# A change to a kernel

A Trainium2 kernel in raw Bass. Each change is traced through the code before it is run; then its result is given, and at the end why.

## The inputs

From the reference program:

~~~python
D_MODEL = 1024
BATCH = 1
SEQ = 512
DEPTH = 1
DIFF_HEADS = 4
DIFF_QK_DIM = 64
DIFF_V_DIM = 2 * DIFF_QK_DIM
DIFF_WIDTH = DIFF_HEADS * DIFF_V_DIM
MOBA_HEADS = 8
MOBA_HEAD_DIM = 64
MOBA_WIDTH = MOBA_HEADS * MOBA_HEAD_DIM
MOBA_BLOCK = 256
MOBA_TOPK = 3
MOBA_Q_CHUNK = 16
MIX_WIDTH = DIFF_WIDTH + MOBA_WIDTH
IN_WIDTH = 4 * DIFF_WIDTH + 4 * MOBA_WIDTH
N_BUCKETS = 32
MAX_DISTANCE = 128
N_BIAS_HEADS = DIFF_HEADS + MOBA_HEADS
Q_BLOCK = 128
NORM_EPS = 1e-6
SUBLN_EPS = 1e-5
NEG = -1e30
kernel_name = "hymba_diff_moba_hybrid"
_drawn_inputs = setup_inputs
def setup_inputs(seed: int = 0) -> dict:
    key = jax.random.key(seed)
    ks = jax.random.split(key, 8)
    x = jax.random.normal(ks[0], (BATCH, SEQ, D_MODEL), jnp.float32)
    norm_pre_g = 1.0 + 0.02 * jax.random.normal(ks[1], (DEPTH, D_MODEL), jnp.float32)
    w_in = jax.random.normal(ks[2], (DEPTH, D_MODEL, IN_WIDTH), jnp.float32) * D_MODEL ** -0.5
    diff_lambda = 0.1 * jax.random.normal(ks[3], (DEPTH, 4, DIFF_QK_DIM), jnp.float32)
    diff_subln_g = 1.0 + 0.02 * jax.random.normal(ks[4], (DEPTH, DIFF_V_DIM), jnp.float32)
    w_out = jax.random.normal(ks[5], (DEPTH, MIX_WIDTH, D_MODEL), jnp.float32) * MIX_WIDTH ** -0.5
    norm_post_g = 1.0 + 0.02 * jax.random.normal(ks[6], (DEPTH, D_MODEL), jnp.float32)
    rel_bias = 0.2 * jax.random.normal(ks[7], (N_BUCKETS, N_BIAS_HEADS), jnp.float32)
    return {"x": x, "norm_pre_g": norm_pre_g, "w_in": w_in, "diff_lambda": diff_lambda,
            "diff_subln_g": diff_subln_g, "w_out": w_out, "norm_post_g": norm_post_g,
            "rel_bias": rel_bias}
def setup_inputs(seed=0):
    import zlib
    import numpy as np
    out = dict(_drawn_inputs(seed))
    spreads = {}
    factors = {'diff_lambda': 8.0, 'diff_subln_g': 4.119, 'norm_post_g': 3.88}
    for name, (base, spread) in spreads.items():
        noise = np.random.default_rng([zlib.crc32(name.encode()), seed]).standard_normal(out[name].shape)
        drawn = base * np.exp(spread * noise) if base else spread * noise
        out[name] = __import__('jax').numpy.asarray(drawn.astype(out[name].dtype))
    for name, factor in factors.items():
        out[name] = (out[name] * factor).astype(out[name].dtype)
    return out
~~~

## The kernel

This version passes the check below. Parts that the changes do not touch are left out, as marked.

~~~python
import math
from contextlib import ExitStack
import concourse.bass as bass
from concourse import mybir
def bass_hymba_diff_moba_layer(
    nc: bass.Bass,
    x: bass.AP,
    norm_pre_g: bass.AP,
    w_in: bass.AP,
    diff_lambda: bass.AP,
    diff_subln_g: bass.AP,
    w_out: bass.AP,
    norm_post_g: bass.AP,
    rel_bias: bass.AP,
    out: bass.AP,
):
# ... lines 17 to 20 left out
    P = 128
    SEQ, DM = x.shape[1], x.shape[2]
    TILES = SEQ // P
    KT = DM // P
    WIDTH = SEQ
    DH = 64
    CHUNKS = WIDTH // P
    DIFF_HEADS = 4
    HEADS = rel_bias.shape[1]
    BUCKETS = rel_bias.shape[0]
    MAX_DISTANCE = 128
    NORM_EPS, SUBLN_EPS = 1e-6, 1e-5
    LAMBDA_INIT = 0.8 - 0.6 * math.exp(-0.3 * 0)
    MASKED = -3e38
    W_SCALE = 64.0
    Q_SCALE = DH ** -0.5 / W_SCALE
    U_SCALE = 1.0 / W_SCALE
# ... lines 38 to 83 stand in the diff
    x_v = x[0].rearrange("(t p) d -> t p d", p=P)
    out_v = out[0].rearrange("(t p) d -> t p d", p=P)
    w_in_v = w_in[0].rearrange("(k p) n -> p k n", p=P)
# ... lines 87 to 93 stand in the diff
            return b
        return next(n for n in range(exact, SEQ + 1)
                    if n == SEQ or min(exact + int(math.log(n / exact) / math.log(MAX_DISTANCE / exact)
                                                   * (BUCKETS - exact)), BUCKETS - 1) >= b)
    ctx = ExitStack()
    with ctx:
        def sb(name, shape, dt=fp32):
            return ctx.enter_context(nc.sbuf_tensor(name, shape, dt))
        def sem(name):
            return ctx.enter_context(nc.semaphore(name))
# ... lines 104 to 109 left out
        y_sb = area[:, 2 * DM:4 * DM].rearrange("p (b d) -> p b d", b=2)
        stage = sb("stage", [P, 4, 2 * WIDTH])
        w_hi = sb("w_hi", [P, 3, KT, WIDTH], fp16)
        w_lo = sb("w_lo", [P, 3, KT, WIDTH], fp16)
        q_hi = sb("q_hi", [P, 2 * CHUNKS, SEQ], fp16)
        q_lo = sb("q_lo", [P, 2 * CHUNKS, SEQ], fp16)
        k_hi = sb("k_hi", [P, 2 * CHUNKS, SEQ], fp16)
        k_lo = sb("k_lo", [P, 2 * CHUNKS, SEQ], fp16)
        at = [q[:, 0:CHUNKS, :].rearrange("p c (e s) -> p (c e) s", s=P) for q in (q_hi, q_lo)]
        a_halves = [k_hi[:, 2 * b:2 * b + 2, :].rearrange("p c s -> p (c s)") for b in range(2)]
        v_hi = sb("v_hi", [P, TILES, 2 * WIDTH], fp16)
        v_lo = sb("v_lo", [P, TILES, 2 * WIDTH], fp16)
        gates = sb("gates", [P, 2, TILES, WIDTH])
        strips = sb("strips", [P, HEADS, SEQ])
        pt = sb("pt", [P, 2, 4 * TILES, P], fp16)
        g_row = sb("g_row", [P, DM])
        g_rows = g_row[0:KT, 0:P]
        g_cols = sb("g_cols", [P, KT])
        subln = sb("subln", [P, 2 * DH])
        tanh_sb = strips[:, 0:2, :]
        heads_out = sb("heads_out", [P, WIDTH])
        junk = sb("junk", [P, DM], fp16)
        ident = sb("ident", [P, P])
        negmax = sb("negmax", [P, NSTEP, 2])
        sums = sb("sums", [P, NSTEP, 2])
        rsums = sb("rsums", [P, NSTEP, 2])
        ratio = sb("ratio", [P, HALF])
        lam_in = sb("lam_in", [P, 4, DH])
        lam_dot = sb("lam_dot", [P, 2])
        lam_exp = sb("lam_exp", [P, 2])
        neglam = sb("neglam", [P, 1])
        minus_half = sb("minus_half", [P, 4])
        x_sq = sb("x_sq", [P, TILES])
# ... lines 143 to 151 stand in the diff
        y_rstd = sb("y_rstd", [P, TILES])
        bias_area = gates[0:HEADS, 0, :, :].rearrange("p t n -> p (t n)")
        row_sb = bias_area[:, 0:ROW]
        rel_t = bias_area[:, ROW:ROW + BUCKETS]
        unit_ps = ctx.enter_context(nc.psum_tensor("unit_ps", [P, 2, 512], fp32))
        score_ps = ctx.enter_context(nc.psum_tensor("score_ps", [P, 4, 512], fp32))
        o_ps = ctx.enter_context(nc.psum_tensor("o_ps", [P, 2, 512], fp32))
# ... lines 159 to 165 left out
        gpre_loaded = sem("gpre_loaded")
        g_turned = sem("g_turned")
        g_scaled = sem("g_scaled")
        gpost_loaded = sem("gpost_loaded")
# ... lines 170 to 176 stand in the diff
        stored_last = sem("stored_last")
        split_hi = sem("split_hi")
        split_lo = sem("split_lo")
        consts_ready = sem("consts_ready")
        ident_zero = sem("ident_zero")
        x_squared = sem("x_squared")
# ... lines 183 to 188 left out
        unit_done = sem("unit_done")
# ... lines 190 to 198 left out
        exp_done = sem("exp_done")
        rsum_ready = sem("rsum_ready")
        ratio_ready = sem("ratio_ready")
# ... lines 202 to 207 left out
        o_freed = sem("o_freed")
        sub_squared = sem("sub_squared")
        sub_mean = sem("sub_mean")
        sub_rstd_ready = sem("sub_rstd_ready")
        sub_scaled = sem("sub_scaled")
        gate_silu = sem("gate_silu")
        diff_gated = sem("diff_gated")
        gated = sem("gated")
        a_hi_ready = sem("a_hi_ready")
        a_split = sem("a_split")
        a_turned = [sem(f"a_turned{i}") for i in range(2)]
# ... lines 219 to 223 left out
        y_ready = sem("y_ready")
        diff_normed = sem("diff_normed")
        block = ctx.enter_context(nc.Block())
        @block.sync
        def _(sp):
            def load_quarter(n):
                if n >= 4:
                    sp.wait_ge(split_lo, n - 3)
                g, k = n // 4, 2 * (n % 4)
                if g < len(GROUPS):
                    col = GROUPS[g][2]
                    src = w_in_v[:, k:k + 2, col:col + WIDTH]
                else:
                    col = (g - len(GROUPS)) * WIDTH
                    src = w_out_v[:, k:k + 2, col:col + WIDTH]
                sp.dma_start(stage[:, n % 4, :].rearrange("p (k n) -> p k n", k=2), src)\
                    .then_inc(w_loaded[n % 4], 16)
            def turn_probs(i):
                n = p_blocks(i)
                if i >= 2:
                    sp.wait_ge(values_done, i - 1)
                sp.wait_ge(p_split, i + 1)
                sp.dma_start_transpose(pt[:, i % 2, 0:2 * n, :], p_halves[:, i % 2, 0:2 * n * P])\
# ... lines 247 to 259 stand in the diff
            load_x(0)
            sp.dma_start(g_rows[:, :], norm_pre_g[0].rearrange("(k p) -> k p", p=P)).then_inc(gpre_loaded, 16)
            load_quarter(0)
            load_quarter(1)
            load_x(1)
            load_quarter(2)
            load_quarter(3)
            load_x(2)
            load_x(3)
            with nc.allow_non_contiguous_dma(reason="32 x 12 table, transposed once"):
# ... lines 270 to 287 stand in the diff
                for t, half in TURN_SLOT.get(j, []):
                    turn_a(t, half)
                for n in SPLIT_IN_SLOT[j]:
                    if n + 4 < QUARTERS:
                        load_quarter(n + 4)
                if j in XRES_SLOT:
                    t = XRES_SLOT[j]
                    sp.wait_ge(split_lo, QUARTERS)
# ... lines 296 to 309 stand in the diff
            nc.gpsimd.memset(ident[:, :], 0.0).then_inc(ident_zero, 1)
            nc.gpsimd.memset(minus_half[:, :], -0.5).then_inc(consts_ready, 1)
            pool.wait_ge(ident_zero, 1)
            nc.gpsimd.affine_select(out=ident[:, :], in_=ident[:, :], compare_op=ALU.not_equal, fill=1.0,
                                    base=0, pattern=[[-1, P]], channel_multiplier=1).then_inc(consts_ready, 1)
            pool.wait_ge(consts_ready, 2)
            for t in range(TILES):
# ... lines 317 to 321 left out
                else:
                    nc.gpsimd.tensor_scalar(x_ms[:, t:t + 1], x_sq[:, t:t + 1], NORM_EPS, 1.0,
                                            ALU.add, ALU.mult).then_inc(x_mean, 1)
                pool.wait_ge(x_mean, t + 1)
                nc.gpsimd.tensor_tensor(x_rstd[:, t:t + 1], x_ms[:, t:t + 1], minus_half[:, 0:1],
# ... lines 327 to 329 left out
            for b in range(BUCKETS):
                lo = first_distance(b)
                hi = first_distance(b + 1) if b + 1 < BUCKETS else SEQ + 1
                last = nc.gpsimd.tensor_copy(row_sb[:, P - 1 + lo:P - 1 + hi],
                                             rel_t[:, b:b + 1].to_broadcast([HEADS, hi - lo]))
                if b == BUCKETS - 1:
# ... lines 336 to 356 stand in the diff
                pool.wait_ge(y_part_ready, i + 1)
                pool.wait_ge(y_squared, 2 * (i + 1))
                nc.gpsimd.tensor_tensor(y_ms[:, t:t + 1], y_sq[:, t, 1:2], y_part[:, t:t + 1],
                                        ALU.add).then_inc(y_mean, 1)
                pool.wait_ge(y_mean, i + 1)
                nc.gpsimd.tensor_tensor(y_rstd[:, t:t + 1], y_ms[:, t:t + 1], minus_half[:, 0:1],
                                        ALU.pow).then_inc(y_rstd_ready, 1)
        @block.tensor
        def _(pe):
# ... lines 366 to 374 left out
            def warm_up(n):
                for _ in range(n):
                    nc.tensor.matmul(unit_ps[:, 1, 0:P], ident[:, :], ident[:, :], start=True, stop=True)
            def unit_quarter(u, q):
                kind, half, i, g = unit_of(u)
                bank = unit_ps[:, u % 2, :]
                if q == 0:
                    if u >= IN_UNITS + 2:
                        pe.wait_ge(y_weighted, u - 1 - IN_UNITS)
                    elif u >= 2:
                        pe.wait_ge(unit_freed, u - 1)
# ... lines 386 to 392 stand in the diff
                for k in (2 * q, 2 * q + 1):
                    wh, wl = w_hi[:, g % 3, k, :], w_lo[:, g % 3, k, :]
                    if kind in "qk":
                        cols = slice(i * P, (i + 1) * P)
                        terms = [(wh[:, cols], ht[:, 0, k, :]), (wh[:, cols], ht[:, 1, k, :]),
                                 (wl[:, cols], ht[:, 0, k, :])]
                    elif kind == "y":
                        ah, al = (at[i % 2][:, 8 * (k // 4) + 4 * h + k % 4, :] for h in range(2))
                        terms = [(ah, wh), (ah, wl), (al, wh)]
                    else:
                        rows = slice(i * P, (i + 1) * P)
                        hh, hl = ht[:, 0, k, rows], ht[:, 1, k, rows]
                        terms = [(hh, wh), (hh, wl), (hl, wh)]
                    for n, (a, b) in enumerate(terms):
                        last = nc.tensor.matmul(bank, a, b, start=(k == 0 and n == 0),
                                                stop=(k == KT - 1 and n == 2))
                if q == 3:
                    last.then_inc(unit_done, 1)
            def scores(i):
                r, t, c = STEPS[i]
                ch, n = r * CHUNKS + c, (t + 1) * P
                pe.wait_ge(unit_freed, UNIT["q", r, c] + 1)
                pe.wait_ge(unit_freed, UNIT["k", r, c] + 1)
                if i >= 2:
                    pe.wait_ge(logits_ready, 2 * (i - 1))
                rows = slice(t * P, (t + 1) * P)
                for a, b, first, final in ((q_hi, k_hi, True, False), (q_hi, k_lo, False, False),
                                           (q_lo, k_hi, False, True)):
                    for m in range(2):
                        part = slice(m * DH, (m + 1) * DH)
                        last = nc.tensor.matmul(score_ps[:, 2 * (i % 2) + m, 0:n], a[part, ch, rows], b[part, ch, 0:n],
                                                start=first, stop=final)
                last.then_inc(score_ready, 1)
            def values(i):
                r, t, c = STEPS[i]
                o = i // 4
                if i % 4 == 0 and o >= 2:
                    pe.wait_ge(o_freed, o - 1)
                pe.wait_ge(unit_freed, UNIT["v", r, t] + 1)
# ... lines 432 to 439 stand in the diff
                        for n, (a, b) in enumerate(((ph, v_hi), (ph, v_lo), (pl, v_hi))):
                            last = nc.tensor.matmul(o_ps[:, o % 2, col:col + width], a, b[:, k, src],
                                                    start=(k == 0 and n == 0), stop=(k == t and n == 2))
# ... lines 443 to 446 left out
            nc.tensor.transpose(unit_ps[:, 0, 0:KT], g_rows[:, :], ident[0:KT, 0:KT]).then_inc(g_turned, 1)
# ... lines 448 to 451 left out
            for u in range(FIRST_UNITS):
                for q in range(4):
                    unit_quarter(u, q)
                    if (u, q) == (0, 1):
                        x_transposes(1)
# ... lines 457 to 467 stand in the diff
                    unit_quarter(u, q)
            for u, q in FILL_LAST:
                unit_quarter(u, q)
        @block.scalar
        def _(act):
            last_square = []
            def square(dst, src, done, count, scale=ROOT_MEAN):
                if last_square:
                    act.wait_ge(*last_square.pop())
                n = src.shape[-1]
                nc.scalar.activation(junk[:, 0:n], src, ACT.Square, scale=scale, accum_out=dst).then_inc(done, 1)
                last_square.append((done, count))
            def split(n):
# ... lines 481 to 487 stand in the diff
                        act.wait_ge(g_scaled, 1)
                    nc.scalar.activation(w_hi[:, g % 3, k, :], src[:, 0, :], ACT.Copy, scale=g_cols[:, k:k + 1])
                    nc.scalar.activation(w_hi[:, g % 3, k + 1, :], src[:, 1, :], ACT.Copy,
                                         scale=g_cols[:, k + 1:k + 2]).then_inc(split_hi, 1)
                else:
                    nc.scalar.activation(w_hi[:, g % 3, k:k + 2, :], src, ACT.Copy,
                                         scale=W_SCALE).then_inc(split_hi, 1)
            def unit(u):
                kind, r, i, g = unit_of(u)
                act.wait_ge(unit_done, u + 1)
                if kind == "y":
                    square(y_sq[:, i, r:r + 1], unit_ps[:, u % 2, :], y_squared, u - IN_UNITS + 1)
                    return
                src = unit_ps[:, u % 2, :]
# ... lines 502 to 509 stand in the diff
                                               scale=U_SCALE)
                elif kind == "q":
                    ins = nc.scalar.activation(q_hi[:, r * CHUNKS + i, :], src, ACT.Copy, scale=Q_SCALE)
                else:
                    ins = nc.scalar.activation(k_hi[:, r * CHUNKS + i, :], src, ACT.Copy, scale=U_SCALE)
                ins.then_inc(unit_read, 1)
            def x_hi(t, part=0):
                act.wait_ge(xt_ready, x_count(t, part))
                dst, src = x_part(t, part)
                nc.scalar.activation(dst[:, 0], src, ACT.Copy).then_inc(ht_hi_ready, 1)
            def exps(i):
                r, t, c = STEPS[i]
                n = (t + 1) * P
                for m in range(2):
# ... lines 524 to 530 stand in the diff
                if i >= 2:
                    act.wait_ge(p_turned[i % 2], 16 * (i // 2))
                if r == 0:
                    act.wait_ge(combined, i + 1)
                else:
                    act.wait_ge(exp_done, 2 * (i + 1))
                hi = p_halves[:, i % 2, 0:p_blocks(i) * P].rearrange("p (m n) -> p m n", m=1 + r)
                nc.scalar.activation(hi, probs[:, i % 2, 0:1 + r, 0:n], ACT.Copy).then_inc(p_hi_ready, 1)
            def a_hi(t, half):
# ... lines 540 to 546 stand in the diff
                act.wait_ge(x_loaded[t], 16)
                square(x_sq[:, t:t + 1], x_sb[:, t, 0:DM // X_PARTS[t]], x_squared, t + 1)
            x_square(0)
# ... lines 550 to 559 left out
            for u in range(FIRST_UNITS):
                if u + 2 < TILES:
                    x_hi(u + 2)
                for n in SPLIT_AT_UNIT[u]:
# ... lines 564 to 568 left out
            for j in range(SLOTS):
                if j >= 1 and j <= NSTEP:
                    p_hi(j - 1)
                if j < NSTEP:
                    exps(j)
                for t, half in TURN_SLOT.get(j, []):
                    a_hi(t, half)
                for n in SPLIT_IN_SLOT[j]:
# ... lines 577 to 589 stand in the diff
        def _(dve):
            def split(n):
                g, k = n // 4, 2 * (n % 4)
                dve.wait_ge(split_hi, n + 1)
                src = stage[:, n % 4, :].rearrange("p (k n) -> p k n", k=2)
                if g < len(GROUPS):
                    nc.vector.scalar_tensor_tensor(w_lo[:, g % 3, k, :], src[:, 0, :], g_cols[:, k:k + 1],
                                                   w_hi[:, g % 3, k, :], ALU.mult, ALU.subtract)
                    nc.vector.scalar_tensor_tensor(w_lo[:, g % 3, k + 1, :], src[:, 1, :],
                                                   g_cols[:, k + 1:k + 2], w_hi[:, g % 3, k + 1, :], ALU.mult,
                                                   ALU.subtract).then_inc(split_lo, 1)
                else:
                    nc.vector.scalar_tensor_tensor(w_lo[:, g % 3, k:k + 2, :], src, W_SCALE,
                                                   w_hi[:, g % 3, k:k + 2, :], ALU.mult,
                                                   ALU.subtract).then_inc(split_lo, 1)
            def unit(u):
                kind, r, i, g = unit_of(u)
                src = unit_ps[:, u % 2, :]
                if kind == "y":
# ... lines 609 to 615 stand in the diff
                        .then_inc(y_weighted, 1)
                    return
                dve.wait_ge(unit_read, u + 1)
                if kind == "g" and r == 0:
# ... lines 620 to 626 stand in the diff
                if kind == "g":
                    ins = nc.vector.scalar_tensor_tensor(gates[:, r, i, :], tanh_sb[:, u % 2, :], 1.0, src,
                                                         ALU.add, ALU.mult)
                else:
                    if kind == "v":
                        hi, lo = (a[:, i, r * WIDTH:(r + 1) * WIDTH] for a in (v_hi, v_lo))
                    elif kind == "q":
                        hi, lo = (a[:, r * CHUNKS + i, :] for a in (q_hi, q_lo))
                    else:
                        hi, lo = (a[:, r * CHUNKS + i, :] for a in (k_hi, k_lo))
                    ins = nc.vector.scalar_tensor_tensor(lo, src, Q_SCALE if kind == "q" else U_SCALE, hi,
                                                         ALU.mult, ALU.subtract)
                ins.then_inc(unit_freed, 1)
            def x_norm(t, part=0):
                dve.wait_ge(x_rstd_ready, t + 1)
                n = DM // X_PARTS[t]
                cols = slice(part * n, (part + 1) * n)
                nc.vector.tensor_scalar(x_sb[:, t, cols], x_sb[:, t, cols], x_rstd[:, t:t + 1], 1.0,
                                        ALU.mult, ALU.mult).then_inc(xs_ready, 1)
            def x_lo(t, part=0):
                dve.wait_ge(ht_hi_ready, x_count(t, part))
                dst, src = x_part(t, part)
                nc.vector.tensor_tensor(dst[:, 1], src, dst[:, 0], ALU.subtract).then_inc(ht_ready, 1)
            def logits(i):
                r, t, c = STEPS[i]
                n = (t + 1) * P
                if i >= 2:
# ... lines 654 to 659 stand in the diff
                                                   in1=strips[:, h, 0:n][:, ::-1], scale=-1.0, scalar=-MASKED,
                                                   op0=ALU.add, op1=ALU.min,
                                                   accum_out=negmax[:, i, m:m + 1]).then_inc(logits_ready, 1)
            def normalizers(i):
# ... lines 664 to 676 stand in the diff
                                                   ALU.add).then_inc(combined, 1)
            def p_lo(i):
                r, t, c = STEPS[i]
                n = (t + 1) * P
                dve.wait_ge(p_hi_ready, i + 1)
                hi, lo = (p_halves[:, i % 2, h * p_blocks(i) * P:(h + 1) * p_blocks(i) * P]
                          .rearrange("p (m n) -> p m n", m=1 + r) for h in range(2))
                nc.vector.tensor_tensor(lo, probs[:, i % 2, 0:1 + r, 0:n], hi, ALU.subtract)\
# ... lines 685 to 720 stand in the diff
                                                   y_rstd[:, t:t + 1], stage[:, t, cols], ALU.mult,
                                                   ALU.add).then_inc(y_ready, 1)
            dve.wait_ge(x_loaded[0], 16)
            nc.vector.tensor_tensor_reduce(out=heads_out[:, :], in0=x_sb[:, 0, DM // 2:], in1=x_sb[:, 0, DM // 2:],
                                           scale=1.0 / DM, scalar=NORM_EPS, op0=ALU.mult, op1=ALU.add,
                                           accum_out=x_half_sq[:, :]).then_inc(x_half_squared, 1)
            dve.wait_ge(g_turned, 1)
            nc.vector.tensor_scalar(g_cols[:, :], unit_ps[:, 0, 0:KT], W_SCALE, 1.0, ALU.mult,
                                    ALU.mult).then_inc(g_scaled, 1)
# ... lines 730 to 744 left out
            for i in range(2):
                nc.vector.tensor_tensor_reduce(out=heads_out[:, i * DH:(i + 1) * DH], in0=lam_in[:, 2 * i, :],
                                               in1=lam_in[:, 2 * i + 1, :], scale=1.0, scalar=0.0,
                                               op0=ALU.mult, op1=ALU.add,
                                               accum_out=lam_dot[:, i:i + 1]).then_inc(lam_dots, 1)
            for u in range(FIRST_UNITS):
                if u + 2 < TILES:
                    x_lo(u + 2)
                for n in SPLIT_AT_UNIT[u]:
                    split(n)
                unit(u)
                if u == 2:
                    dve.wait_ge(lam_exps, 1)
# ... lines 758 to 764 stand in the diff
                if j >= 1 and j <= NSTEP:
                    p_lo(j - 1)
                for t, half in TURN_SLOT.get(j, []):
# ... lines 768 to 792 stand in the diff
    import concourse.bacc as _bacc
    from concourse import mybir as _mybir
    from concourse.bass_utils import run_bass_kernel_spmd as _run
    nc = _bacc.Bacc("TRN2", target_bir_lowering=False, num_devices=1)
    arrays, args = {}, []
    for name in _INS:
        a = _np.ascontiguousarray(inputs[name])
        arrays[f"in_{name}_dram"] = a
        args.append(nc.dram_tensor(f"in_{name}_dram", a.shape, _mybir.dt.from_np(a.dtype),
                                   kind="ExternalInput").ap())
    shape = arrays["in_x_dram"].shape
    args.append(nc.dram_tensor("out_dram", shape, _mybir.dt.float32, kind="ExternalOutput").ap())
# ... lines 805 to 807 left out
~~~

## The check

Each version is built for the chip and then run in the instruction-level simulator with its race detector on. The run must end, and the outputs must be finite and agree with the reference within bounds. A version can fail by a data race, a semaphore race, a deadlock, NaN or inf, wrong values, a read of memory that it has not written, or a refusal by the build. The simulator fills memory that was never written with NaN and refuses most reads of bytes that still belong to an earlier tile. The race detector takes semaphore waits and drains, with what follows from them, as order. Queue order serves between TensorE's matmuls and transposes, except in the row-tile case below; on another engine it does not order a compute instruction's write after an earlier compute instruction's read, whatever the distance. It also counts as data races, when nothing orders them, two engines on one PSUM bank and 32-partition quadrant, reads included; two matmuls from different row tiles of one tiling mode into one bank and quadrant; and two Pool instructions in which different Q7 cores both read or both write the same 16 partitions, the cores being counted from each operand's start partition. A wait on an engine's compute instruction covers its earlier compute instructions. Most reads of SBUF or PSUM bytes last written under another tensor's name are refused, padding included.

## Change 1, to the kernel above

~~~diff
--- before.py
+++ after.py
@@ -38,46 +38,51 @@
     ROOT_MEAN = DM ** -0.5
     GATE_SCALE = 2.0 * W_SCALE
     D = WIDTH
-    GROUPS = [("v", 0, 2 * D), ("q", 0, 0), ("k", 0, D), ("v", 1, 6 * D), ("q", 1, 4 * D), ("k", 1, 5 * D),
+    GROUPS = [("v", 0, 2 * D), ("q", 0, 0), ("k", 0, D), ("q", 1, 4 * D), ("k", 1, 5 * D), ("v", 1, 6 * D),
               ("g", 1, 7 * D), ("g", 0, 3 * D)]
+    GROUP = {(kind, region): g for g, (kind, region, _) in enumerate(GROUPS)}
     IN_UNITS = len(GROUPS) * TILES
     Y_UNITS = 2 * TILES
     UNITS = IN_UNITS + Y_UNITS
     QUARTERS = 4 * (len(GROUPS) + 2)
-    DOWN = list(range(TILES - 1, -1, -1))
+    FIRST = [("v", 0, t) for t in range(TILES)] + [("q", 0, 0), ("q", 0, 1), ("k", 0, 0)]
+    ORDER = FIRST + [("k", 0, 1), ("q", 0, 2), ("q", 0, 3), ("k", 0, 2), ("k", 0, 3)]
+    ORDER += [(kind, 1, c) for half in ((0, 1), (2, 3)) for kind in "qk" for c in half]
+    ORDER += [(kind, r, t) for kind, r in (("v", 1), ("g", 1), ("g", 0)) for t in range(TILES)]
+    ORDER += [("y", half, t) for t in range(TILES) for half in range(2)]
+    UNIT = {name: u for u, name in enumerate(ORDER)}
+    FIRST_UNITS = len(FIRST)
     def unit_of(u):
-        if u >= IN_UNITS:
-            y = u - IN_UNITS
-            return "y", y % 2, DOWN[y // 2], len(GROUPS) + y % 2
-        kind, region, _ = GROUPS[u // TILES]
-        i = u % TILES
-        return kind, region, DOWN[i] if kind == "g" else i, u // TILES
-    UNIT = {unit_of(u)[:3]: u for u in range(UNITS)}
-    STEPS = [(r, t, c) for r in range(2) for t in DOWN for c in range(CHUNKS)]
+        kind, region, i = ORDER[u]
+        return kind, region, i, len(GROUPS) + region if kind == "y" else GROUP[kind, region]
+    LAST_OF_GROUP = [max(u for u in range(UNITS) if unit_of(u)[3] == g) for g in range(len(GROUPS) + 2)]
+    STEPS = [(0, t, c) for c in range(CHUNKS) for t in (3, 0, 2, 1)]
+    STEPS += [(1, t, c) for t in range(TILES) for c in range(CHUNKS)]
     NSTEP = len(STEPS)
     SLOTS = NSTEP + 2
     HALF = NSTEP // 2
-    FIRST_UNITS = 3 * TILES
-    shares = [(2, 1)] * NSTEP + [(2, 1), (1, 0)]
+    MORE = [j for j in range(HALF) if j % 2 == 0] + [20, 22] + list(range(24, 32))
+    shares = [(2, 2) if j in MORE else (2, 1) for j in range(SLOTS)]
     quarters = iter((u, q) for u in range(FIRST_UNITS, UNITS) for q in range(4))
     FILL = [tuple([next(quarters) for _ in range(n)] for n in share) for share in shares]
     FILL_END = [[u for part in FILL[j] for u, q in part if q == 3] for j in range(SLOTS)]
     WARM_UP = (8, 2, 8)
-    XRES_SLOT = {25 + t: t for t in range(TILES)}
-    STORE_SLOT = {31: 3, 33: 2}
+    XRES_SLOT = {29 + t: t for t in range(TILES)}
+    STORE_SLOT = {32: 0, 33: 1}
     FILL_LAST = sorted(quarters, key=lambda uq: uq[0] >= UNITS - 2 and (1 + uq[1] // 2, uq[0]) or (0, uq[0]))
     LAST_UNITS = [u for u, q in FILL_LAST if q == 3]
-    SPLIT_AHEAD = 4
-    SPLIT_AT_UNIT = [[u + SPLIT_AHEAD] if u < 2 * TILES else [2 * u - SPLIT_AHEAD, 2 * u - SPLIT_AHEAD + 1]
-                     for u in range(FIRST_UNITS)]
-    SPLIT_SLOTS = [j for j in range(6 * TILES) if j not in (4, 6, 10, 14)]
-    SPLIT_IN_SLOT = [[5 * TILES + n for n, slot in enumerate(SPLIT_SLOTS) if slot == j] for j in range(SLOTS)]
-    TURN_ORDER = [(t, half) for t in DOWN for half in range(2)]
-    TURN_SLOT = {23: [(3, 0), (3, 1)], 25: [(2, 0)], 26: [(2, 1)], 30: [(1, 0), (1, 1)], 33: [(0, 0)]}
-    POST_SLOT = {STEPS[i][:2]: i + 2 for i in range(NSTEP) if i % 4 == 3}
+    SPLIT_AT_UNIT = [[4], [5, 6], [7, 8], [9, 10], [11], [12], [13]]
+    SPLIT_SLOTS = [0, 1] + list(range(4, 12)) + list(range(13, 29))
+    SPLIT_IN_SLOT = [[14 + n for n, slot in enumerate(SPLIT_SLOTS) if slot == j] for j in range(SLOTS)]
+    TURN_ORDER = [(t, half) for t in range(TILES) for half in range(2)]
+    TURN_SLOT = {26: [(0, 0), (0, 1)], 27: [(1, 0), (1, 1)], 31: [(2, 0), (2, 1)], 33: [(3, 0)]}
+    POST_SLOT = {(r, n): r * HALF + 4 * n + 5 for r in range(2) for n in range(4)}
     X_PARTS = [2] + [1] * (TILES - 1)
     def x_count(t, part=0):
         return sum(X_PARTS[:t]) + part + 1
+    def place(i):
+        r, t, c = STEPS[i]
+        return c * TILES + t if r == 0 else i
     def p_blocks(i):
         r, t, _ = STEPS[i]
         return (1 + r) * (t + 1)
@@ -87,7 +92,8 @@
     w_out_v = w_out[0].rearrange("(k p) n -> p k n", p=P)
     ROW = SEQ + P
     bias_rows = nc.dram_tensor("bias_rows", (HEADS, ROW), fp32, kind="Internal")
-    strip_view = bass.AP(tensor=bias_rows, offset=0, ap=[[1, P], [ROW, HEADS], [1, SEQ]])
+    def strip_view(lo, hi):
+        return bass.AP(tensor=bias_rows, offset=lo * ROW, ap=[[1, P], [ROW, hi - lo], [1, SEQ]])
     def first_distance(b):
         exact = BUCKETS // 2
         if b <= exact:
@@ -143,9 +149,9 @@
         x_half_sq = sb("x_half_sq", [P, 1])
         x_ms = sb("x_ms", [P, TILES])
         x_rstd = sb("x_rstd", [P, TILES])
-        sub_sq = sb("sub_sq", [P, TILES, DIFF_HEADS])
-        sub_ms = sb("sub_ms", [P, TILES, DIFF_HEADS])
-        sub_rstd = sb("sub_rstd", [P, TILES, DIFF_HEADS])
+        sub_sq = sb("sub_sq", [P, DIFF_HEADS, TILES])
+        sub_ms = sb("sub_ms", [P, DIFF_HEADS, TILES])
+        sub_rstd = sb("sub_rstd", [P, DIFF_HEADS, TILES])
         y_sq = sb("y_sq", [P, TILES, 2])
         y_part = sb("y_part", [P, TILES])
         y_ms = sb("y_ms", [P, TILES])
@@ -170,7 +176,7 @@
         small_loaded = sem("small_loaded")
         rel_loaded = sem("rel_loaded")
         rows_stored = sem("rows_stored")
-        strips_loaded = sem("strips_loaded")
+        strips_loaded = [sem(f"strips_loaded{r}") for r in range(2)]
         w_loaded = [sem(f"w_loaded{i}") for i in range(4)]
         xres_loaded = sem("xres_loaded")
         stored = [sem(f"stored{i}") for i in range(2)]
@@ -247,13 +253,13 @@
                     .then_inc(p_turned[i % 2], 16)
             def turn_a(t, half):
                 n = TURN_ORDER.index((t, half))
-                if t < 2:
-                    sp.wait_ge(unit_done, UNIT["y", 1, t + 2] + 1)
+                if t >= 2:
+                    sp.wait_ge(unit_done, UNIT["y", 1, t - 2] + 1)
                 sp.wait_ge(a_split, n + 1)
                 sp.dma_start_transpose(at[t % 2][:, 8 * half:8 * half + 8, :], a_halves[half])\
                     .then_inc(a_turned[half], 16)
             def store_rows(t):
-                sp.wait_ge(y_ready, TILES - t)
+                sp.wait_ge(y_ready, t + 1)
                 sp.dma_start(out_v[t], y_sb[:, t % 2, :]).then_inc(stored[t % 2], 16)
             def load_x(t):
                 sp.dma_start(x_sb[:, t, :], x_v[t]).then_inc(x_loaded[t], 16)
@@ -270,18 +276,18 @@
                 sp.dma_start(rel_t, rel_bias.rearrange("b h -> h b")).then_inc(rel_loaded, 16)
             sp.dma_start(lam_in[:, :, :], diff_lambda[0].partition_broadcast(P)).then_inc(small_loaded, 16)
             sp.dma_start(subln[:, :], diff_subln_g[0].partition_broadcast(P)).then_inc(small_loaded, 16)
-            for n in range(4, 8):
+            for n in range(4, 9):
                 load_quarter(n)
             sp.wait_ge(row_built, 1)
             sp.dma_start(bias_rows.ap(), row_sb).then_inc(rows_stored, 16)
-            load_quarter(8)
             sp.wait_ge(rows_stored, 16)
-            sp.dma_start(strips[:, :, :], strip_view).then_inc(strips_loaded, 16)
-            sp.wait_ge(g_turned, 1)
-            sp.dma_start(g_row[:, :], norm_post_g[0].partition_broadcast(P)).then_inc(gpost_loaded, 16)
+            sp.dma_start(strips[:, 0:DIFF_HEADS, :], strip_view(0, DIFF_HEADS)).then_inc(strips_loaded[0], 16)
             for u in range(1, FIRST_UNITS):
                 for n in SPLIT_AT_UNIT[u]:
                     load_quarter(n + 4)
+            sp.dma_start(strips[:, DIFF_HEADS:HEADS, :], strip_view(DIFF_HEADS, HEADS)).then_inc(strips_loaded[1], 16)
+            sp.wait_ge(g_turned, 1)
+            sp.dma_start(g_row[:, :], norm_post_g[0].partition_broadcast(P)).then_inc(gpost_loaded, 16)
             for j in range(SLOTS):
                 if 1 <= j <= NSTEP:
                     turn_probs(j - 1)
@@ -296,14 +302,14 @@
                     sp.dma_start(stage[:, t, :], x_v[t]).then_inc(xres_loaded, 16)
                 if j in STORE_SLOT:
                     store_rows(STORE_SLOT[j])
-            turn_a(0, 1)
-            store_rows(1)
+            turn_a(TILES - 1, 1)
+            store_rows(TILES - 2)
             for half in range(2):
                 cols = slice(half * WIDTH, (half + 1) * WIDTH)
                 sp.wait_ge(y_ready, TILES + half)
-                sp.dma_start(out_v[0][:, cols], y_sb[:, 0, cols]).then_inc(stored_last, 16)
-            sp.wait_ge(stored[0], 16)
-            sp.wait_ge(stored[1], 16 * 2)
+                sp.dma_start(out_v[TILES - 1][:, cols], y_sb[:, (TILES - 1) % 2, cols]).then_inc(stored_last, 16)
+            sp.wait_ge(stored[0], 16 * 2)
+            sp.wait_ge(stored[1], 16)
             sp.wait_ge(stored_last, 16 * 2)
         @block.gpsimd
         def _(pool):
@@ -336,21 +342,22 @@
                     last.then_inc(row_built, 1)
             pool.wait_ge(small_loaded, 32)
             keep = (1.0 - LAMBDA_INIT) ** 2
-            for i, t in enumerate(DOWN):
-                pool.wait_ge(sub_squared, DIFF_HEADS * (i + 1))
-                nc.gpsimd.tensor_scalar(sub_ms[:, t, :], sub_sq[:, t, :], 1.0 / (2 * DH * keep),
+            for c in range(DIFF_HEADS):
+                pool.wait_ge(sub_squared, TILES * (c + 1))
+                nc.gpsimd.tensor_scalar(sub_ms[:, c, :], sub_sq[:, c, :], 1.0 / (2 * DH * keep),
                                         SUBLN_EPS / keep, ALU.mult, ALU.add).then_inc(sub_mean, 1)
-                pool.wait_ge(sub_mean, i + 1)
-                nc.gpsimd.tensor_tensor(sub_rstd[:, t, :], sub_ms[:, t, :], minus_half[:, :],
+                pool.wait_ge(sub_mean, c + 1)
+                nc.gpsimd.tensor_tensor(sub_rstd[:, c, :], sub_ms[:, c, :], minus_half[:, :],
                                         ALU.pow).then_inc(sub_rstd_ready, 1)
-                pool.wait_ge(sub_rstd_ready, i + 1)
-                rows = gates[:, 0, t, :].rearrange("p (h d) -> p h d", h=DIFF_HEADS)
-                nc.gpsimd.tensor_tensor(rows, rows, sub_rstd[:, t, :].unsqueeze(2).to_broadcast([P, DIFF_HEADS, P]),
+                pool.wait_ge(sub_rstd_ready, c + 1)
+                rows = gates[:, 0, :, c * P:(c + 1) * P]
+                nc.gpsimd.tensor_tensor(rows, rows, sub_rstd[:, c, :].unsqueeze(2).to_broadcast([P, TILES, P]),
                                         ALU.mult).then_inc(sub_scaled, 1)
-                pool.wait_ge(sub_scaled, i + 1)
-                nc.gpsimd.tensor_tensor(rows, rows, subln[:, :].unsqueeze(1).to_broadcast([P, DIFF_HEADS, P]),
+                pool.wait_ge(sub_scaled, c + 1)
+                nc.gpsimd.tensor_tensor(rows, rows, subln[:, :].unsqueeze(1).to_broadcast([P, TILES, P]),
                                         ALU.mult).then_inc(diff_normed, 1)
-            for i, t in enumerate(DOWN):
+            for t in range(TILES):
+                i = t
                 pool.wait_ge(y_squared, 2 * i + 1)
                 nc.gpsimd.tensor_scalar(y_part[:, t:t + 1], y_sq[:, t, 0:1], NORM_EPS * W_SCALE ** 2, 1.0,
                                         ALU.add, ALU.mult).then_inc(y_part_ready, 1)
@@ -386,7 +393,7 @@
                     if kind != "y":
                         pe.wait_ge(ht_ready, x_count(i if kind in "vg" else TILES - 1))
                 if kind == "y" and q % 2 == 0:
-                    pe.wait_ge(a_turned[q // 2], 16 * (TILES - i))
+                    pe.wait_ge(a_turned[q // 2], 16 * (i + 1))
                 if (u, q) == (0, 2):
                     pe.wait_ge(ht_ready, 2)
                 pe.wait_ge(split_lo, 4 * g + q + 1)
@@ -432,8 +439,9 @@
                 pe.wait_ge(p_turned[i % 2], 16 * (i // 2 + 1))
                 width = 2 * DH // (1 + r)
                 for m in range(1 + r):
-                    col = c * P + m * width
-                    src = slice(r * WIDTH + col, r * WIDTH + col + width)
+                    col = (c if r else t) * P + m * width
+                    lo = r * WIDTH + c * P + m * width
+                    src = slice(lo, lo + width)
                     for k in range(t + 1):
                         block = m * (t + 1) + k
                         ph, pl = pt[:, i % 2, block, :], pt[:, i % 2, p_blocks(i) + block, :]
@@ -457,11 +465,15 @@
                 if u + 2 < TILES:
                     x_transposes(u + 2)
             for j in range(SLOTS):
+                if j == 0:
+                    for u, q in FILL[0][0]:
+                        unit_quarter(u, q)
                 if j < NSTEP and j % 2 == 0:
                     scores(j)
                     scores(j + 1)
-                for u, q in FILL[j][0]:
-                    unit_quarter(u, q)
+                if j > 0:
+                    for u, q in FILL[j][0]:
+                        unit_quarter(u, q)
                 if j >= 2:
                     values(j - 2)
                 for u, q in FILL[j][1]:
@@ -481,7 +493,7 @@
                 g, k = n // 4, 2 * (n % 4)
                 act.wait_ge(w_loaded[n % 4], 16 * (n // 4 + 1))
                 if g >= 3:
-                    act.wait_ge(unit_done, 4 * (g - 2))
+                    act.wait_ge(unit_done, LAST_OF_GROUP[g - 3] + 1)
                 src = stage[:, n % 4, :].rearrange("p (k n) -> p k n", k=2)
                 if g < len(GROUPS):
                     if n == 0:
@@ -502,8 +514,8 @@
                 if kind == "g":
                     act.wait_ge(unit_freed, u - 1)
                     act.wait_ge(logits_ready, NSTEP)
-                    if r == 0 and TILES - 1 - i >= 2:
-                        act.wait_ge(diff_gated, TILES - 2 - i)
+                    if r == 0 and i >= 2:
+                        act.wait_ge(diff_gated, i - 1)
                     ins = nc.scalar.activation(tanh_sb[:, u % 2, :], src, ACT.Tanh, scale=0.5 * U_SCALE)
                 elif kind == "v":
                     ins = nc.scalar.activation(v_hi[:, i, r * WIDTH:(r + 1) * WIDTH], src, ACT.Copy,
@@ -524,7 +536,7 @@
                     act.wait_ge(logits_ready, 2 * i + m + 1)
                     nc.scalar.activation(probs[:, i % 2, m, 0:n], probs[:, i % 2, m, 0:n], ACT.Exp,
                                          bias=negmax[:, i, m:m + 1], scale=-1.0,
-                                         accum_out=sums[:, i, m:m + 1]).then_inc(exp_done, 1)
+                                         accum_out=sums[:, place(i), m:m + 1]).then_inc(exp_done, 1)
             def p_hi(i):
                 r, t, c = STEPS[i]
                 n = (t + 1) * P
@@ -540,7 +552,7 @@
                 n = TURN_ORDER.index((t, half))
                 if n >= 2:
                     act.wait_ge(a_turned[half], 16 * (n // 2))
-                act.wait_ge(gated if half else diff_gated, TILES - t)
+                act.wait_ge(gated if half else diff_gated, t + 1)
                 nc.scalar.activation(a_halves[half][:, 0:WIDTH], gates[:, half, t, :], ACT.Copy,
                                      scale=1.0 / GATE_SCALE).then_inc(a_hi_ready, 1)
             def x_square(t):
@@ -577,13 +589,13 @@
                     split(n)
                 for u in FILL_END[j]:
                     unit(u)
-                for (r, t), s in POST_SLOT.items():
+                for (r, c), s in POST_SLOT.items():
                     if s == j - 1 and r == 0:
-                        act.wait_ge(o_freed, TILES - t)
-                        for h in range(DIFF_HEADS):
-                            square(sub_sq[:, t, h:h + 1], gates[:, 0, t, h * P:(h + 1) * P], sub_squared,
-                                   DIFF_HEADS * (TILES - 1 - t) + h + 1, scale=1.0)
-            a_hi(0, 1)
+                        act.wait_ge(o_freed, c + 1)
+                        for t in range(TILES):
+                            square(sub_sq[:, c, t:t + 1], gates[:, 0, t, c * P:(c + 1) * P], sub_squared,
+                                   TILES * c + t + 1, scale=1.0)
+            a_hi(TILES - 1, 1)
             for u in LAST_UNITS:
                 unit(u)
         @block.vector
@@ -609,7 +621,7 @@
                     dve.wait_ge(y_squared, u - IN_UNITS + 1)
                     if u == IN_UNITS:
                         dve.wait_ge(gpost_loaded, 16)
-                    if i < 2:
+                    if i >= 2:
                         dve.wait_ge(stored[i % 2], 16)
                     cols = slice(r * WIDTH, (r + 1) * WIDTH)
                     nc.vector.tensor_tensor(y_sb[:, i % 2, cols], src, g_row[:, cols], ALU.mult)\
@@ -620,7 +632,7 @@
                     nc.vector.scalar_tensor_tensor(tanh_sb[:, u % 2, :], tanh_sb[:, u % 2, :], 1.0, src,
                                                    ALU.add, ALU.mult).then_inc(unit_freed, 1)
                     dve.wait_ge(unit_freed, u + 1)
-                    dve.wait_ge(diff_normed, TILES - i)
+                    dve.wait_ge(diff_normed, DIFF_HEADS)
                     nc.vector.tensor_tensor(gates[:, 0, i, :], gates[:, 0, i, :], tanh_sb[:, u % 2, :],
                                             ALU.mult).then_inc(diff_gated, 1)
                     return
@@ -654,6 +666,8 @@
                     dve.wait_ge(p_hi_ready, i - 1)
                     dve.wait_ge(p_split, i - 1)
                 dve.wait_ge(score_ready, i + 1)
+                if i == HALF:
+                    dve.wait_ge(strips_loaded[1], 16)
                 for m in range(2):
                     h = c if r == 0 else DIFF_HEADS + 2 * c + m
                     nc.vector.tensor_tensor_reduce(out=probs[:, i % 2, m, 0:n], in0=score_ps[:, 2 * (i % 2) + m, 0:n],
@@ -664,13 +678,14 @@
                 r, t, c = STEPS[i]
                 n = (t + 1) * P
                 dve.wait_ge(exp_done, 2 * (i + 1))
-                nc.vector.reciprocal(rsums[:, i, :], sums[:, i, :]).then_inc(rsum_ready, 1)
+                nc.vector.reciprocal(rsums[:, place(i), :], sums[:, place(i), :]).then_inc(rsum_ready, 1)
                 if r == 0:
                     dve.wait_ge(rsum_ready, i + 1)
                     if i == 0:
                         dve.wait_ge(lam_ready, 1)
-                    nc.vector.scalar_tensor_tensor(ratio[:, i:i + 1], rsums[:, i, 1:2], neglam[:, :],
-                                                   sums[:, i, 0:1], ALU.mult, ALU.mult).then_inc(ratio_ready, 1)
+                    nc.vector.scalar_tensor_tensor(ratio[:, i:i + 1], rsums[:, place(i), 1:2], neglam[:, :],
+                                                   sums[:, place(i), 0:1], ALU.mult, ALU.mult)\
+                        .then_inc(ratio_ready, 1)
                     dve.wait_ge(ratio_ready, i + 1)
                     p0, p1 = probs[:, i % 2, 0, 0:n], probs[:, i % 2, 1, 0:n]
                     nc.vector.scalar_tensor_tensor(p0, p1, ratio[:, i:i + 1], p0, ALU.mult,
@@ -685,36 +700,33 @@
                     .then_inc(p_split, 1)
             def a_lo(t, half):
                 dve.wait_ge(a_hi_ready, TURN_ORDER.index((t, half)) + 1)
-                dve.wait_ge(gated if half else diff_gated, TILES - t)
+                dve.wait_ge(gated if half else diff_gated, t + 1)
                 nc.vector.scalar_tensor_tensor(a_halves[half][:, WIDTH:2 * WIDTH], gates[:, half, t, :],
                                                1.0 / GATE_SCALE, a_halves[half][:, 0:WIDTH], ALU.mult,
                                                ALU.subtract).then_inc(a_split, 1)
-            def head_rows(r, t, dst):
-                i0 = r * HALF + 4 * (TILES - 1 - t)
+            def head_rows(r, n, dst):
+                i0 = r * HALF + 4 * n
                 o = i0 // 4
                 dve.wait_ge(values_done, i0 + 4)
                 dve.wait_ge(rsum_ready, i0 + 4)
-                heads = DIFF_HEADS * (1 + r)
+                heads = 4 * (1 + r)
                 f = rsums[:, i0:i0 + 4, 0] if r == 0 else rsums[:, i0:i0 + 4, :].rearrange("p i m -> p (i m)")
-                nc.vector.tensor_tensor(dst.rearrange("p (h d) -> p h d", h=heads),
-                                        o_ps[:, o % 2, :].rearrange("p (h d) -> p h d", h=heads),
+                nc.vector.tensor_tensor(dst, o_ps[:, o % 2, :].rearrange("p (h d) -> p h d", h=heads),
                                         f.unsqueeze(2).to_broadcast([P, heads, WIDTH // heads]),
                                         ALU.mult).then_inc(o_freed, 1)
             def gate_moba(t):
-                i = TILES - 1 - t
-                if i:
-                    dve.wait_ge(gated, i)
-                head_rows(1, t, heads_out[:, :])
-                dve.wait_ge(o_freed, TILES + i + 1)
+                if t:
+                    dve.wait_ge(gated, t)
+                head_rows(1, t, heads_out[:, :].rearrange("p (h d) -> p h d", h=2 * CHUNKS))
+                dve.wait_ge(o_freed, TILES + t + 1)
                 nc.vector.tensor_tensor(gates[:, 1, t, :], heads_out[:, :], gates[:, 1, t, :],
                                         ALU.mult).then_inc(gated, 1)
             def finish_rows(t):
-                i = TILES - 1 - t
-                parts = 1 if t else 2
+                i = t
+                parts = 1 if t < TILES - 1 else 2
                 dve.wait_ge(y_weighted, 2 * (i + 1))
                 dve.wait_ge(y_rstd_ready, i + 1)
-                if i == 0:
-                    dve.wait_ge(xres_loaded, 16 * TILES)
+                dve.wait_ge(xres_loaded, 16 * (t + 1))
                 for part in range(parts):
                     cols = slice(part * DM // parts, (part + 1) * DM // parts)
                     nc.vector.scalar_tensor_tensor(y_sb[:, t % 2, cols], y_sb[:, t % 2, cols],
@@ -758,7 +770,7 @@
                     nc.vector.scalar_tensor_tensor(neglam[:, :], lam_exp[:, 1:2], -LAMBDA_INIT,
                                                    lam_exp[:, 0:1], ALU.add, ALU.subtract)\
                         .then_inc(lam_ready, 1)
-            dve.wait_ge(strips_loaded, 16)
+            dve.wait_ge(strips_loaded[0], 16)
             for j in range(SLOTS):
                 if j < NSTEP:
                     logits(j)
@@ -768,25 +780,25 @@
                     a_lo(t, half)
                 if j < NSTEP:
                     normalizers(j)
-                for (r, t), s in POST_SLOT.items():
+                for (r, n), s in POST_SLOT.items():
                     if s == j and r == 1:
-                        gate_moba(t)
-                for (r, t), s in POST_SLOT.items():
+                        gate_moba(n)
+                for (r, n), s in POST_SLOT.items():
                     if s == j - 1 and r == 0:
-                        head_rows(0, t, gates[:, 0, t, :])
-                for t in DOWN[:-1]:
+                        head_rows(0, n, gates[:, 0, :, n * P:(n + 1) * P])
+                for t in range(TILES - 1):
                     if UNIT["y", 1, t] in (FILL_END[j - 1] if j else []):
                         finish_rows(t)
                 for n in SPLIT_IN_SLOT[j]:
                     split(n)
                 for u in FILL_END[j]:
                     unit(u)
-            a_lo(0, 1)
+            a_lo(TILES - 1, 1)
             for u in LAST_UNITS:
                 unit(u)
-                if UNIT["y", 1, 1] == u - 1:
-                    finish_rows(1)
-            finish_rows(0)
+                if UNIT["y", 1, TILES - 2] == u - 1:
+                    finish_rows(TILES - 2)
+            finish_rows(TILES - 1)
 _INS = ["x", "norm_pre_g", "w_in", "diff_lambda", "diff_subln_g", "w_out", "norm_post_g", "rel_bias"]
 def kernel(**inputs):
     import numpy as _np
~~~

### Trace

1. Hunks in order.
- Constants: GROUPS puts v1 after k1. ORDER replaces the computed unit order, FIRST_UNITS becomes 7, STEPS for r=0 goes c-major with t in (3,0,2,1), and r=1 has t ascending. New fill shares, slot tables, POST_SLOT and `place`.
- `strip_view` becomes a function, `strips_loaded` becomes two semaphores, and sub_* become [P, head, tile].
- sync: turn_a, store_rows, split strip loads, the g_row load moved, the tail stores.
- Pool: sub-norm per head c over all tiles.
- PE: y wait, values column, FILL[0][0] before scores.
- ACT: LAST_OF_GROUP wait, `place` in accum_out, squares per head.
- DVE: `place`, head_rows, finish_rows, xres wait per tile, strips wait at i == HALF.

2. Unit numbers. FIRST: v0 t0-3 = 0-3, q00=4, q01=5, k00=6. Then k01=7, q02=8, q03=9, k02=10, k03=11. Region 1: q10=12, q11=13, k10=14, k11=15, q12=16, q13=17, k12=18, k13=19. v1 = 20-23, g1 = 24-27, g0 = 28-31, y = 32-39 with (half 0, t0)=32, (1, t0)=33. `unit_of` returns region=half and i=t, so `u - IN_UNITS` = 2t+half agrees with the y_squared counts.

3. Fill. NSTEP=32, SLOTS=34, HALF=16. MORE = even j below 16 (8 slots), 20, 22, 24-31: 18 slots of 4 quarters. The other 16 have 3. The total is 72+48 = 120 quarters; needed are 33*4 = 132, so 12 remain, units 37-39. Cumulative before slot j: for j up to 16 each pair gives 7; j=16: 56. Slots 16-19 give 12: 68. 20:4=72, 21:3=75, 22:4=79, 23:3=82, then 24-31 four each: 114 after 31, 117, 120. Unit u ends at quarter 4(u-6).

4. Scores against units. Pairs are issued at even j. c=0 needs q00, k00 (units 4, 6): freed before the loop. Step 4 (c=1) at slot 4 needs unit 7: 14 quarters done, units 7-9 complete (12). Step 8 (c=2) needs units 8, 10: 28 quarters, through 13. Step 12 needs 11: 42 quarters, through 16. Step 16 (r=1, c=0, t=0) at slot 16 needs 12 and 14: 56 quarters, through 20. Steps 18, 19 need c=2, 3, units 16-19: fine. Does DVE free them first? DVE processes logits(j) before unit(u) of slot j, and those units ended in earlier slots. At slot 4, scores(4), scores(5) need unit 7 freed; unit 7 ends at quarter 4, in slot 0 (4 quarters). Closed.

5. Slot 0 places FILL[0][0], two quarters of unit 7, before scores(0). Unit 7 uses bank 1 and waits `unit_freed, 6`, meaning unit 5 freed, done in the first loop. Quarters 0, 1 of k group g=2 need split_lo 9 and 10; SPLIT_AT_UNIT covers 4-13 in the first loop. Scores(0) then needs unit 6 freed, also in that loop. No circular wait.

6. Splits against units. SPLIT_SLOTS: 0, 1, 4-11, 13-28: 2+8+16 = 26, quarters 14-39. Total QUARTERS = 40; 0-13 are split by the end of the first loop. k0 (g=2) ends at quarter 11. Region 1 q is g=3 (12-15): unit 12 starts after 20 quarters, in slot 5 (slots 0-5 end at 21). Quarters 14, 15 are split in slots 0, 1. ACT for g=3 needs `unit_done, LAST_OF_GROUP[0]+1` = 4: done. g=4 (16-19): LAST_OF_GROUP[1] = unit 9, wait 10; split 16 in slot 4. Unit 9 ends at 12 quarters, slot 3. Order within slot 4 is fine. g=5 (v1, 20-23): needs unit 11 done; split 20 falls in slot 8; unit 11 ends at 20 quarters, slot 5. Fine. g=6 (24-27): needs group 3's last, unit 17, wait 18. List positions: slots 0, 1, 4..11 carry 14-23; slot 13 carries 24, 14:25, 15:26, 16:27. Unit 17 ends at 44 quarters: after slot 12, 6*7+4 = 46. Slot 12. Closed. g=7 (28-31), slots 17-20: needs unit 19 (LAST of k1), 52 quarters: after slot 14, 53. Fine. g=8 (32-35), slots 21-24: needs group 5's last, unit 23, ending at 68 quarters, slot 19. g=9 (36-39), slots 25-28: needs g1's last, unit 27, at 84 quarters: after slot 23 = 82, slot 24 ends at 86. Fine.
Are splits ahead of use? g=4 units 14, 15 start at quarter 28, slot 8; splits 16-19 are in slots 4-7. Unit 20 starts at 52, slot 14; splits 20-23 in slots 8-11. Unit 24 starts at 68, slot 20; splits 24-27 done at 16. Unit 28 starts at 84, slot 24; 28-31 by 20. Unit 32 at 100, slot 28 (98-102); 32-35 by slot 24. Unit 33 at 104, slot 29; 36-39 by slot 28. All fine.
w slot reuse, DVE side: w_lo overwritten after ACT's wait and split_hi. Fine.

7. Loader on sync. Initial 0-3, then 4-8 (`range(4, 9)`). For u from 1, SPLIT_AT_UNIT[1..6] = 5..13 gives loads 9-17. No gap. Slots: splits 14 onward load 18 onward. Load 8 waits split_lo 5, split 4 at unit 0 on DVE, which needs ht. `row_built` now comes after load 8: Pool's row building needs rel_loaded, earlier. No cycle.

8. Strips. row_sb and rel_t live in gates[0:12, 0]. `rows_stored` is waited on sync before strips; DVE's first gates write, head_rows(0), follows strips_loaded[0], hence ordered. The second strip load sits after loads 9-17; load 17 waits split_lo 14, met at unit 6 in the first DVE loop, before strips_loaded[0] is needed. Strips 4-11 written by DMA; tanh_sb is strips[:, 0:2], only after `logits_ready, NSTEP`, where heads 0 and 1 are read no more. That wait is 32 increments at two per step, so steps 0-15, all of region 0. Step 16 on DVE first waits `strips_loaded[1]`. Offset `lo * ROW` picks row 4. Each load has its own semaphore, which closes both.

9. Head layout. For r=0, `place(i)` = 4c+t; steps 4c..4c+3 fill slots 4c..4c+3 of sums. `head_rows(0, n)` waits `rsum_ready, i0 + 4`, takes rsums[4n:4n+4, 0] and o_ps columns t*P, written to `gates[:, 0, :, n*P:(n+1)*P]`, shape [P,4,128]. values uses `col = t * P` and `lo = c * P`, so columns match. Each column's accumulation finishes before the next start flag in its bank. o_freed: values(8) at slot 10 needs 1, given at DVE slot 6; values(24) at slot 26 needs 5, given by gate_moba(0) in slot 21. Head c's squares wait `o_freed, c + 1`; Pool waits 4(c+1) and scales 128 columns by sub_rstd[:, c, t]. All consistent.

10. Gating. g0 units 28-31 end at quarters 88, 92, 96, 100: slots 25, 26, 27, 28. diff_normed 4 follows the c=3 squares in slot 18. turns: (0,·) slot 26 needs diff_gated 1 (slot 25) and gated 1 (slot 21); (1,·) slot 27 needs 2 (slot 26) and gated 2 (slot 25); (2,·) slot 31 needs unit 33 done, quarter 108, slot 30; (3,0) slot 33 needs unit 35 done, quarter 116, slot 32. (3,1) after the loop needs gated 4, slot 33. No cycle.

11. Tail. finish_rows(0) runs in DVE slot 31 (unit 33 ended in slot 30), finish_rows(1) in slot 33, finish_rows(2) after unit 38. Unit 36 waits stored[0] 16 from the store of slot 32; unit 38 waits stored[1] from slot 33. y_ready reaches 4 and 5 for the split last tile. These agree.

12. The xres wait. The loads are `sp.dma_start(stage[:, t, :], x_v[t]).then_inc(xres_loaded, 16)` in sync slots 29, 30, 31, 32, one semaphore for all four. Formerly DVE waited once for `16 * TILES`; now it waits `16 * (t + 1)`. Can the first 16 come from another load? finish_rows(0) waits 16 in DVE slot 31. By then sync may have issued loads 0, 1 and 2: between them it waits only `split_lo, QUARTERS`, values_done, p_split, a_split and unit_done. None follows from load 0's completion. The slot 32 store waits y_ready, but after load 3 is issued.

13. Does queue order repair it? The Trainium skill's DMA page says completion is not FIFO per issuing engine, and that two DMAs in flight sharing one semaphore can satisfy a count before the earlier one has landed; an intermediate value does not say whose bytes arrived. So 16 can be met by a mix of load 0's and load 1's increments, while `stage[:, 0, :]` is still being written and finish_rows(0) reads it. Nothing closes this. x_loaded, w_loaded, p_turned and stored were checked: each is per slot or serialized by a consumer wait.

14. Weighing. The schedule, fills, layouts and tail counts close. The surviving fault is the partial wait on the shared xres_loaded, where increments of different unordered DMAs can meet one threshold. It holds on every schedule as an ordering gap. The read of stage is a data race in consequence, but the ambiguous wait is met first. The forecast is a semaphore race at finish_rows(0)'s wait.

Verdict before the run: it fails with a semaphore race (chance of passing: 8 in 100).

### Result

The version failed with a semaphore race.

~~~text
SemaphoreRace: DVE (I-3561) waits for semaphore $117 xres_loaded >= 16, which can be met by SP (I-237) (incremented it to 16) and also by SP (I-242) (incremented it to 32): on hardware the wait may pass after either.
~~~

## Trying a fix

Steps 12 and 13 already found this fault. I-3561 is the `xres_loaded >= 16` wait in `finish_rows(0)`; I-237 and I-242 are two of the four residual loads sharing semaphore $117, taking it to 16 and 32. Each tile's wait needs a semaphore raised only by its own load.

~~~diff
--- before.py
+++ after.py
@@ -179,5 +179,5 @@
         strips_loaded = [sem(f"strips_loaded{r}") for r in range(2)]
         w_loaded = [sem(f"w_loaded{i}") for i in range(4)]
-        xres_loaded = sem("xres_loaded")
+        xres_loaded = [sem(f"xres_loaded{t}") for t in range(TILES)]
         stored = [sem(f"stored{i}") for i in range(2)]
         stored_last = sem("stored_last")
@@ -300,5 +300,5 @@
                     t = XRES_SLOT[j]
                     sp.wait_ge(split_lo, QUARTERS)
-                    sp.dma_start(stage[:, t, :], x_v[t]).then_inc(xres_loaded, 16)
+                    sp.dma_start(stage[:, t, :], x_v[t]).then_inc(xres_loaded[t], 16)
                 if j in STORE_SLOT:
                     store_rows(STORE_SLOT[j])
@@ -727,5 +727,5 @@
                 dve.wait_ge(y_weighted, 2 * (i + 1))
                 dve.wait_ge(y_rstd_ready, i + 1)
-                dve.wait_ge(xres_loaded, 16 * (t + 1))
+                dve.wait_ge(xres_loaded[t], 16)
                 for part in range(parts):
                     cols = slice(part * DM // parts, (part + 1) * DM // parts)
~~~

Each semaphore receives one load's 16 increments, so the wait for 16 proves that `stage[:, t, :]` has landed, and the per-tile waits stay. A single wait for all four in DVE slot 31 would deadlock: load 3 follows `turn_probs(31)`, which needs `p_split` from DVE slot 32. Three more semaphores are needed, likely within the 256 on the core, of which some are reserved. The remaining risk is an ordering fault in the new schedule that this message hid, though the counts of steps 2 to 11 hold. Chance of passing: 84 in 100.

The patched version passed the check.

The pass confirms that one semaphore per residual load clears the reported race, and that the build takes three more semaphores; the patched version was not run on a chip. It cures the fault: each tile now waits for its own load alone, so no overlap is given up. The try's "needs" is stricter than the rule: with one shared semaphore, a wait on sync for each load's completion before the next load is issued would also make the counts unambiguous, but it would keep the loads from overlapping. The forecast's "the counts of steps 2 to 11 hold" is false in one detail: step 6 starts units 14 and 15 together at quarter 28, but unit 15 starts at quarter 32, slot 9.

## Why change 1 failed

The deciding rule is in the Trainium skill's DMA page: completion is not FIFO per issuing engine, so a shared count can be reached before the earlier data lands. The passing kernel was protected by one wait for `16 * TILES` at `i == 0`, which only all four completions meet. By that page a chip is exposed too: DVE could add a stale `stage` row into the output. How often that would happen was not measured.

The trace in hindsight. The trace's forecast was right. Step 12 decided it, with step 13 supplying the rule. Step 6 has one false detail: "g=4 units 14, 15 start at quarter 28, slot 8"; unit 14 does, while unit 15 starts at quarter 32, slot 9. Its conclusion stands, since splits 16-19 are in slots 4-7. Step 13's "were checked" for the other semaphores shows no work on the page. Step 14's claim that the ambiguous wait is met before a data race was a guess until the message. The patched version's pass, with only this semaphore changed, settles in the simulator the doubts over fills, strips, head layout, gating and the tail. The data race on `stage` that step 14 adds is the same fault, gone in the patched version.

To carry over. When one wait for the total of several DMAs is split into per-transfer waits, check whether those DMAs can be in flight together on one semaphore. If so, an intermediate multiple of 16 does not identify which transfer landed.
